# A change to a kernel

A Trainium2 kernel in Tile for eight cores. Each change is traced through the code before it is run; then its result is given, and at the end why.

## The inputs

From the reference program:

~~~python
D_MODEL = 1024
BATCH = 1
SEQ = 1024
DEPTH = 1
CHUNK = 64
POOL_WIDTH = 512
POOL_WINDOWS = (2, 4, 8, 16)
POOL_GROUPS = len(POOL_WINDOWS)
POOL_GROUP_DIM = POOL_WIDTH // POOL_GROUPS
HEAD_DIM = 64
N_Q_HEADS = 8
N_KV_HEADS = 2
GQA_GROUP = N_Q_HEADS // N_KV_HEADS
WINDOW = 128
WINDOW_CHUNKS = WINDOW // CHUNK
ROPE_THETA = 500000.0
ROT_DIM = HEAD_DIM // 4
Q_WIDTH = N_Q_HEADS * HEAD_DIM
KV_WIDTH = N_KV_HEADS * HEAD_DIM
IN_WIDTH = POOL_WIDTH + Q_WIDTH + 2 * KV_WIDTH + 2 * D_MODEL
SPLITS = (POOL_WIDTH,
          POOL_WIDTH + Q_WIDTH,
          POOL_WIDTH + Q_WIDTH + KV_WIDTH,
          POOL_WIDTH + Q_WIDTH + 2 * KV_WIDTH,
          POOL_WIDTH + Q_WIDTH + 2 * KV_WIDTH + D_MODEL)
PEER_HEADS = 8
PEER_QDIM = 256
PEER_HALF = PEER_QDIM // 2
N_KEYS = 128
N_EXPERTS = N_KEYS * N_KEYS
PEER_TOPK = 16
PEER_BLOCK = 128
EPS = 1e-6
kernel_name = "chunk_causal_pool_swa_peer_hybrid"
_drawn_inputs = setup_float32
def setup_float32(seed: int = 0) -> dict:
    key = jax.random.key(0)
    ks = jax.random.split(key, 17)
    f32 = jnp.float32
    n = lambda k, shape: jax.random.normal(k, shape, f32)
    return {
        "x": n(ks[0], (BATCH, SEQ, D_MODEL)),
        "g_mix": 1.0 + 0.02 * n(ks[1], (DEPTH, D_MODEL)),
        "w_in": n(ks[2], (DEPTH, D_MODEL, IN_WIDTH)) * D_MODEL ** -0.5,
        "w_pool_grp": n(ks[3], (DEPTH, POOL_GROUPS, POOL_GROUP_DIM, POOL_GROUP_DIM)) * POOL_GROUP_DIM ** -0.5,
        "pool_scale": 1.0 + 0.02 * n(ks[4], (DEPTH, POOL_WIDTH)),
        "attn_sinks": 0.5 * n(ks[5], (DEPTH, N_Q_HEADS)),
        "w_branch_pool": n(ks[6], (DEPTH, POOL_WIDTH, D_MODEL)) * POOL_WIDTH ** -0.5,
        "w_branch_attn": n(ks[7], (DEPTH, Q_WIDTH, D_MODEL)) * Q_WIDTH ** -0.5,
        "w_out": n(ks[8], (DEPTH, D_MODEL, D_MODEL)) * D_MODEL ** -0.5,
        "g_ffn": 1.0 + 0.02 * n(ks[9], (DEPTH, D_MODEL)),
        "w_peer_q": n(ks[10], (DEPTH, D_MODEL, PEER_HEADS * PEER_QDIM)) * D_MODEL ** -0.5,
        "peer_keys_1": n(ks[11], (DEPTH, N_KEYS, PEER_HALF)) * PEER_HALF ** -0.5,
        "peer_keys_2": n(ks[12], (DEPTH, N_KEYS, PEER_HALF)) * PEER_HALF ** -0.5,
        "expert_down": n(ks[13], (DEPTH, N_EXPERTS, D_MODEL)) * D_MODEL ** -0.5,
        "expert_up": n(ks[14], (DEPTH, N_EXPERTS, D_MODEL)) * PEER_HEADS ** -0.5,
        "g_final": 1.0 + 0.02 * n(ks[15], (D_MODEL,)),
    }
def setup_float32(seed=0):
    import zlib
    import numpy as np
    out = dict(_drawn_inputs(seed))
    spreads = {}
    factors = {'g_mix': 2.83, 'pool_scale': 9.47, 'attn_sinks': 64.0, 'g_final': 23.536, 'g_ffn': 22.391}
    for name, (base, spread) in spreads.items():
        noise = np.random.default_rng([zlib.crc32(name.encode()), seed]).standard_normal(out[name].shape)
        drawn = base * np.exp(spread * noise) if base else spread * noise
        out[name] = __import__('jax').numpy.asarray(drawn.astype(out[name].dtype))
    for name, factor in factors.items():
        out[name] = (out[name] * factor).astype(out[name].dtype)
    return out
def setup_inputs():
    return {k: jnp.asarray(v).astype(jnp.bfloat16) for k, v in setup_float32(0).items()}
~~~

## The kernel

This version passes the check below. Parts that the changes do not touch are left out, as marked.

~~~python
import numpy as np
import ml_dtypes
import concourse.bass as bass
import concourse.tile as tile
from concourse import mybir
BF = mybir.dt.bfloat16
F32 = mybir.dt.float32
I32 = mybir.dt.int32
ACTF = mybir.ActivationFunctionType
ALU = mybir.AluOpType
AX = mybir.AxisListType
CORES = ("core_a", "core_b", "hbm")
GROUPS = [list(range(8))]
CAND = [(0, 1, 16), (1, 2, 8), (2, 3, 5), (3, 4, 4), (4, 5, 3), (5, 8, 2), (8, 16, 1)]
NCAND = sum((a1 - a0) * nb for a0, a1, nb in CAND)
def input_shard_spec():
    return {
        "expert_down": (None, CORES, None),
        "expert_up": (None, CORES, None),
        "w_peer_q": (None, None, CORES),
    }
def _tables():
# ... lines 23 to 46 left out
    sel = np.zeros((128, 2, 32), np.float32)
# ... lines 48 to 59 left out
class _Mem:
    def __init__(self, pool, ranges):
        self.pool = pool
        self.free = [[a * 1024, b * 1024] for a, b in ranges]
    def tile(self, shape, dtype, name, at=None):
        n = int(np.prod(shape[1:])) * (2 if dtype == BF else 4)
        n = (n + 31) // 32 * 32
        if at is None:
            for r in self.free:
                if r[1] - r[0] >= n:
                    off = r[0]
                    r[0] += n
                    break
            else:
                raise ValueError(f"no room for {name}: {n}")
        else:
            off = int(at * 1024)
        return self.pool.tile(shape, dtype, name=name, offset=off)
def kernel(tc, ins, outs):
# ... lines 79 to 91 left out
    sy, ve, sc, pe, gp = nc.sync, nc.vector, nc.scalar, nc.tensor, nc.gpsimd
# ... lines 93 to 98 left out
    with ExitStack() as top:
        cp = top.enter_context(tc.tile_pool(name="const", bufs=1))
        def load(t, src, eng=sy):
            eng.dma_start(out=t, in_=src)
        tps = top.enter_context(tc.tile_pool(name="tps", bufs=2, space=bass.MemoryType.PSUM))
        ps = pps = top.enter_context(tc.tile_pool(name="ps", bufs=3, space=bass.MemoryType.PSUM))
        pb = top.enter_context(tc.tile_pool(name="pb", bufs=3, space=bass.MemoryType.PSUM))
        mp = top.enter_context(tc.tile_pool(name="mem", bufs=1))
        pp = _Mem(mp, [(132, 160)])
        pl = _Mem(mp, [(116, 132), (160, 188)])
        x_own = cp.tile([128, 1024], BF, name="x_own")
        x_win = pp.tile([128, 1024], BF, name="x_win")
        w_qkv = pp.tile([128, 8, 768], BF, name="w_qkv", at=64)
        idb = cp.tile([128, 128], BF, name="idb")
# ... lines 113 to 120 left out
        rope_o = pp.tile([128, 32], F32, name="rope_o")
        rope_w = pp.tile([64, 32], F32, name="rope_w")
        vecs = pp.tile([12, 128], BF, name="vecs")
        load(vecs[0:8], ins["g_mix"][0].rearrange("(k p) -> k p", p=128), gp)
        load(vecs[8:12], ins["pool_scale"][0].rearrange("(k p) -> k p", p=128), gp)
        g_ffn = pl.tile([128, 1024], BF, name="g_ffn")
        ones = cp.tile([1, 128], BF, name="ones")
        load(g_ffn[0:1], ins["g_ffn"][0:1, :], gp)
        gp.memset(ones[:], 1.0)
        sk_all = pp.tile([128, 8], BF, name="sk_all")
# ... lines 131 to 133 left out
        maskr = pp.tile([128, 64], BF, name="maskr")
        load(maskr[:], mask_d[bass.ds(pid, 1), :].to_broadcast((128, 64)))
        w_p = pp.tile([128, 8, 512], BF, name="w_p", at=76)
        for k2 in range(4):
            load(w_p[:, 2 * k2:2 * k2 + 2], w_in[:, 2 * k2:2 * k2 + 2, 0:512])
        w_gp = pp.tile([128, 8, 1024], BF, name="w_gp", at=32)
        load(w_gp[:, :, 0:512], w_in[:, :, 1280:1792])
        w_grp = pl.tile([128, 4, 128], BF, name="w_grp")
        band = pl.tile([128, 4, 128], BF, name="band")
        bandh = pl.tile([128, 4, 128], BF, name="bandh")
# ... lines 144 to 148 left out
        w_ga = pp.tile([128, 8, 1024], BF, name="w_ga", at=48)
        load(w_ga[:, :, 0:512], w_in[:, :, 2304:2816])
        load(w_ga[:, :, 512:1024], w_in[:, :, 2816:3328])
        w_bp = pp.tile([128, 4, 1024], BF, name="w_bp", at=84)
        w_ba = pp.tile([128, 4, 1024], BF, name="w_ba", at=92)
        wba = ins["w_branch_attn"][0].rearrange("(g j d) n -> g d j n", g=2, j=4)
        for hf in range(2):
# ... lines 156 to 159 left out
        w_out = pp.tile([128, 8, 1024], BF, name="w_out", at=100)
# ... lines 161 to 163 left out
        kb = cp.tile([128, 2, 128], BF, name="kb")
        load(kb[:, 0], ins["peer_keys_1"][0])
        load(kb[:, 1], ins["peer_keys_2"][0])
        wq = pp.tile([128, 8, 256], BF, name="wq", at=0)
        load(wq[:], ins["w_peer_q"][0].rearrange("(p k) n -> p k n", k=8))
        D = [pp.tile([128, 4, 1024], BF, name=f"D{q}", at=32 + 8 * q) for q in range(4)]
        def load_d(q, qa=range(4)):
            dq = ins["expert_down"][0][512 * q:512 * q + 512].rearrange("(g i) n -> i g n", i=32)
            for a in qa:
                load(D[q][32 * a:32 * a + 32].rearrange("p b (g n) -> p (b g) n", n=256), dq[:, :, 256 * a:256 * a + 256])
        load_d(0)
        load_d(1, range(1))
        cslot = cp.tile([128, NCAND], I32, name="cslot")
        sinkt = pp.tile([128, 2, 2, 2], BF, name="sinkt")
        for j2 in range(2):
            rw = slice(64 * j2, 64 * j2 + 64)
            for c in range(2):
                gp.tensor_copy(sinkt[rw, :, c], sk_all[rw].rearrange("p (g jp j2) -> p j2 g jp", g=2, jp=2)[:, j2])
        iota_k = cp.tile([128, 128], I32, name="iota_k")
        gp.iota(iota_k[:], pattern=[[1, 128]], base=0, channel_multiplier=0)
        iota_e = cp.tile([128, 128, 16], BF, name="iota_e")
        gp.tensor_copy(iota_e[:], iota_k[:].unsqueeze(2).to_broadcast((128, 128, 16)))
        nhalf = cp.tile([128, 2], F32, name="nhalf")
        gp.memset(nhalf[:], -0.5)
        wu = cp.tile([128, 256], BF, name="wu")
        ve.memset(wu[:], 0.0)
        def warm(n):
            wu_ps = pb.tile([128, 256], F32, name="wu_ps", tag="pb")
            for _ in range(n):
                pe.matmul(wu_ps[:], lhsT=wu[:, 0:128], rhs=wu[:], start=True, stop=True)
        top.enter_context(tc.manual_schedule(engines={mybir.EngineType.PE}))
        warm(21)
        def rstd(r, ss, p0=0, ss2=None):
            ve.tensor_scalar(out=r, in0=ss, scalar1=1e-6 if ss2 is None else ss2, scalar2=None if ss2 is None else 1e-6,
                             op0=ALU.add, op1=ALU.bypass if ss2 is None else ALU.add)
            gp.tensor_tensor(out=r, in0=r, in1=nhalf[p0:p0 + r.shape[0], 0:r.shape[1]], op=ALU.pow)
        def rstd_sc(r, ss, base):
            sc.activation(r, ss, ACTF.Sqrt, bias=base)
            ve.reciprocal(r, r)
        def mean_sq(junk, x, acc):
            sc.activation(junk, x, ACTF.Square, scale=1.0 / 32, accum_out=acc)
        junk = pl.tile([128, 1024], F32, name="junk")
        hT = pp.tile([128, 8, 192], BF, name="hT")
        gT = pp.tile([128, 12], F32, name="gT")
        tpv = tps.tile([128, 8, 128], BF, name="tp", tag="tp")
# ... lines 209 to 211 left out
        for hf in range(2):
            ks = slice(4 * hf, 4 * hf + 4)
            tp1 = tps.tile([128, 8, 128], BF, name="tp", tag="tp")
# ... lines 215 to 219 left out
        tp2 = tps.tile([128, 8, 128], BF, name="tp", tag="tp")
        for k in range(8):
            pe.transpose(tp2[:, k, 0:64], x_win[0:64, 128 * k:128 * k + 128], idb[0:64, 0:64])
        ve.tensor_tensor(out=hT[:, :, 0:64], in0=tp2[:, :, 0:64],
                         in1=gT[:, 0:8].unsqueeze(2).to_broadcast((128, 8, 64)), op=ALU.mult)
        ssx = pp.tile([128, 2], F32, name="ssx")
        r2 = pp.tile([128, 2], F32, name="r2")
# ... lines 227 to 229 left out
        rh = pp.tile([128, 1], F32, name="rh")
        ve.tensor_scalar(out=rh[:], in0=r2[:, 0:1], scalar1=0.5, scalar2=None, op0=ALU.mult)
        r_o, r_w = r2[:, 0:1], r2[:, 1:2]
        def mm8(ps, lo, hi, w, c0, c1):
            for k in range(8):
                pe.matmul(ps, lhsT=hT[:, k, lo:hi], rhs=w[:, k, c0:c1], start=(k == 0), stop=(k == 7))
        q_ps = pps.tile([128, 512], F32, name="q_ps", tag="ps")
        kv_ps = pps.tile([128, 512], F32, name="kv_ps", tag="ps")
        kvw_ps = pps.tile([128, 512], F32, name="kvw_ps", tag="ps")
# ... lines 239 to 243 left out
        q_sb = pp.tile([128, 4, 2, 64], BF, name="q_sb")
        k_sb = pp.tile([128, 2, 64], BF, name="k_sb")
        kw_sb = pp.tile([64, 2, 64], BF, name="kw_sb")
        v_own = pp.tile([128, 128], BF, name="v_own")
        v_win = pp.tile([128, 128], BF, name="v_win")
        def rope(ps, nh, n, tab, r, tag):
            a = pl.tile([n, nh, 16], F32, name="ra_" + tag)
            b = pl.tile([n, nh, 16], F32, name="rb_" + tag)
            bc = lambda lo, hi: tab[:, lo:hi].unsqueeze(1).to_broadcast((n, nh, hi - lo))
            for o, i, lo, hi in ((a[:], ps[:, :, 0:16], 0, 16), (b[:, :, 0:8], ps[:, :, 8:16], 16, 24),
                                 (b[:, :, 8:16], ps[:, :, 0:8], 24, 32)):
                ve.scalar_tensor_tensor(out=o, in0=i, scalar=r, in1=bc(lo, hi), op0=ALU.mult, op1=ALU.mult)
            return a, b
# ... lines 257 to 266 left out
        ve.tensor_tensor(out=k_sb[:, :, 0:16], in0=a[:], in1=b[:], op=ALU.add)
        sc.mul(kw_sb[:, :, 16:64], kvw[:, :, 16:64], r_w[0:64])
        a, b = rope(kvw, 2, 64, rope_w[:], r_w[0:64], "kw")
        ve.tensor_tensor(out=kw_sb[:, :, 0:16], in0=a[:], in1=b[:], op=ALU.add)
        sc.mul(v_own[:], kv_ps[:, 128:256], r_o)
        sc.mul(v_win[:], kvw_ps[:, 128:256], r_w)
        pw_ps = pb.tile([128, 512], F32, name="pw_ps", tag="pb")
        p_ps = pb.tile([128, 512], F32, name="p_ps", tag="pb")
        def pool_mm(ks):
            for k in ks:
                pe.matmul(pw_ps[:], lhsT=hT[:, k, 0:128], rhs=w_p[:, k], start=(k == 0), stop=(k == 7))
                pe.matmul(p_ps[:], lhsT=hT[:, k, 64:192], rhs=w_p[:, k], start=(k == 0), stop=(k == 7))
        ths = {}
        def gate(nm, hf, w):
            g_ps = pps.tile([128, 512], F32, name="g_ps", tag="ps")
            mm8(g_ps[:], 64, 192, w, 512 * hf, 512 * hf + 512)
            th = ths[nm, hf] = pl.tile([128, 512], F32, name=f"th_{nm}{hf}")
            return lambda: sc.activation(th[:], g_ps[:], ACTF.Tanh, scale=rh[:])
        pool_mm(range(8))
        qT = pp.tile([128, 2, 4, 64], BF, name="qT")
        kT = pp.tile([128, 192], BF, name="kT")
        tp3 = tps.tile([128, 8, 128], BF, name="tp", tag="tp")
# ... lines 289 to 292 left out
        p_hi = pp.tile([128, 512], BF, name="p_hi")
        p_lo = pp.tile([128, 512], BF, name="p_lo")
        pw_hi = pp.tile([128, 512], BF, name="pw_hi")
        pw_lo = pp.tile([128, 512], BF, name="pw_lo")
# ... lines 297 to 301 left out
        ve.scalar_tensor_tensor(out=p_lo[:], in0=p_ps[:], scalar=r_o, in1=p_hi[:], op0=ALU.mult, op1=ALU.subtract)
        ve.scalar_tensor_tensor(out=pw_lo[:], in0=pw_ps[:], scalar=r_w, in1=pw_hi[:], op0=ALU.mult,
                                op1=ALU.subtract)
        gate("gp", 0, w_gp)()
        exps = pp.tile([128, 8, 128], BF, name="exps")
        mx = pp.tile([128, 8], F32, name="mx")
        negm = pp.tile([128, 8], F32, name="negm")
        rs = pp.tile([128, 8], F32, name="rs")
        es = pp.tile([128, 8], F32, name="es")
        rinv = pp.tile([128, 8], F32, name="rinv")
        PT = pp.tile([128, 8, 128], BF, name="PT")
# ... lines 313 to 315 left out
        for g in range(2):
            h4 = slice(4 * g, 4 * g + 4)
            s_ps = pps.tile([128, 2, 2, 128], F32, name="s_ps", tag="ps")
# ... lines 319 to 330 left out
        def expo(g):
            h4 = slice(4 * g, 4 * g + 4)
            for bk in range(4 * g, 4 * g + 4):
                sc.activation(exps[:, bk], s_pss[g][:, bk // 2 % 2, bk % 2], ACTF.Exp, bias=negm[:, bk:bk + 1],
                              scale=0.125, accum_out=rs[:, bk:bk + 1])
            sc.activation(es[:, h4], es[:, h4], ACTF.Exp)
        def norm(g):
            h4 = slice(4 * g, 4 * g + 4)
            ve.tensor_tensor(out=rs[:, h4], in0=rs[:, h4], in1=es[:, h4], op=ALU.add)
            ve.reciprocal(rinv[:, h4], rs[:, h4])
            ve.tensor_tensor(out=exps[:, h4], in0=exps[:, h4], in1=rinv[:, h4].unsqueeze(2).to_broadcast((128, 4, 128)),
                             op=ALU.mult)
        pl_ps = pb.tile([128, 4, 128], F32, name="pl_ps", tag="pb")
# ... lines 344 to 349 left out
        pl_hi = pp.tile([128, 4, 128], BF, name="pl_hi")
        pl_lo = pp.tile([128, 4, 128], BF, name="pl_lo")
        sc.copy(pl_hi[:], pl_ps[:])
        ve.tensor_tensor(out=pl_lo[:], in0=pl_ps[:], in1=pl_hi[:], op=ALU.subtract)
        gb_pss = []
        for hf in range(2):
            gb_pss.append(pb.tile([128, 512], F32, name="gb_ps", tag="pb"))
# ... lines 357 to 359 left out
        yg_ps = pb.tile([128, 4, 128], F32, name="yg_ps", tag="pb")
# ... lines 361 to 363 left out
        yg = pp.tile([128, 4, 128], F32, name="yg")
        yg_hi = pp.tile([128, 4, 128], BF, name="yg_hi")
        yg_lo = pp.tile([128, 4, 128], BF, name="yg_lo")
        expo(1)
        norm(0)
        ve.tensor_tensor(out=yg[:], in0=yg_ps[:], in1=psc.unsqueeze(2).to_broadcast((128, 4, 128)), op=ALU.mult)
# ... lines 370 to 372 left out
        ve.tensor_tensor(out=yg_lo[:], in0=yg[:], in1=yg_hi[:], op=ALU.subtract)
        for hf in range(2):
            sc.copy(g_ffn[:, 512 * hf:512 * hf + 512], gb_pss[hf][:])
        gate("ga", 0, w_ga)()
        tp4 = tps.tile([128, 8, 128], BF, name="tp", tag="tp")
# ... lines 378 to 381 left out
        a_ps = pb.tile([128, 4, 128], F32, name="a_ps", tag="pb")
# ... lines 383 to 389 left out
        aT = pp.tile([128, 4, 128], BF, name="aT")
        ve.tensor_copy(aT[:], a_ps[:])
        m_sb = pl.tile([128, 1024], BF, name="m_sb")
        mT = pl.tile([128, 8, 128], BF, name="mT")
        def branch(hf, lhs, w):
            ps_ = pb.tile([128, 512], F32, name="br_ps", tag="pb")
            n = 0
            for g in range(4):
                for l in lhs:
                    pe.matmul(ps_[:], lhsT=l[:, g], rhs=w[:, g, 512 * hf:512 * hf + 512], start=(n == 0),
                              stop=(n == 4 * len(lhs) - 1))
                    n += 1
            return ps_
        def gated(nm, hf, y_ps):
            th = ths[nm, hf]
            ve.scalar_tensor_tensor(out=th[:], in0=th[:], scalar=1.0, in1=y_ps[:], op0=ALU.add, op1=ALU.mult)
        def merge(hf):
            cs = slice(512 * hf, 512 * hf + 512)
            ve.tensor_tensor(out=m_sb[:, cs], in0=ths["gp", hf][:], in1=ths["ga", hf][:], op=ALU.add)
        def merge_t(hf):
            tp5 = tps.tile([128, 8, 128], BF, name="tp", tag="tp")
            ks = slice(4 * hf, 4 * hf + 4)
            for k in range(4 * hf, 4 * hf + 4):
                pe.transpose(tp5[:, k], m_sb[:, 128 * k:128 * k + 128], idb[:])
            if hf == 0:
                sc.mul(mT[:, ks], tp5[:, ks], 0.5)
            else:
                ve.tensor_scalar(out=mT[:, ks], in0=tp5[:, ks], scalar1=0.5, scalar2=None, op0=ALU.mult)
# ... lines 418 to 424 left out
        x1 = cp.tile([128, 1024], F32, name="x1")
        ssf = pl.tile([128, 3], F32, name="ssf")
        r_f = cp.tile([128, 1], F32, name="r_f")
        oc = [slice(0, 512), slice(512, 768), slice(768, 1024)]
        o_pss = [pps.tile([128, 512], F32, name="o_ps", tag="ps") for _ in oc]
# ... lines 430 to 432 left out
        root = cp.tile([128, 1], F32, name="root")
        sc.activation(root[:], rh[:], ACTF.Sqrt)
        def out_mm(i, ks):
            for k in ks:
                pe.matmul(o_ps[i], lhsT=mT[:, k], rhs=w_out[:, k, oc[i]], start=False, stop=(k == 7))
# ... lines 438 to 445 left out
        hf32 = pl.tile([128, 1024], F32, name="hf32")
        hb = pl.tile([128, 1024], BF, name="hb")
        h_T = cp.tile([128, 8, 128], BF, name="h_T")
        def gain_f(i):
            ve.tensor_tensor(out=hf32[:, oc[i]], in0=o_ps[i], in1=g_ffn[:, oc[i]], op=ALU.mult)
# ... lines 451 to 453 left out
        ve.tensor_scalar(out=ssf[:, 0:1], in0=ssf[:, 0:1], scalar1=ssf[:, 1:2], scalar2=1e-6, op0=ALU.add, op1=ALU.add)
        gain_f(1)
        rstd_sc(r_f[:], ssf[:, 2:3], ssf[:, 0:1])
        ve.scalar_tensor_tensor(out=hb[:, oc[2]], in0=o_ps[2], scalar=r_f[:], in1=g_ffn[:, oc[2]], op0=ALU.mult, op1=ALU.mult)
        ve.tensor_scalar(out=hb[:, 0:256], in0=hf32[:, 0:256], scalar1=r_f[:], scalar2=None, op0=ALU.mult)
        sc.mul(hb[:, 256:768], hf32[:, 256:768], r_f[:])
        for hf in range(2):
            tp6 = tps.tile([128, 8, 128], BF, name="tp", tag="tp")
            for k in range(4):
                pe.transpose(tp6[:, k], hb[:].rearrange("t (p k) -> t k p", k=8)[:, 4 * hf + k], idb[:])
            for q2 in range(2):
                (ve.tensor_copy, sc.copy)[hf](h_T[:, 4 * hf + 2 * q2:4 * hf + 2 * q2 + 2], tp6[:, 2 * q2:2 * q2 + 2])
        for i in range(3):
            sc.copy(x1[:, oc[i]], o_ps[i])
        ep = _Mem(mp, [(184, 189)])
        hA = ep.tile([128, 8, 8, 128], BF, name="hA", at=64)
        GrP = [ep.tile([128, 2, 8, 16, 16], BF, name=f"GrP{g}", at=(80, 88, 132, 140)[g]) for g in range(4)]
        Gr = [GrP[j // 2][:, j % 2] for j in range(8)]
        Yr = {j: ep.tile([128, 1024], BF, name=f"Yr{j}", at=144 + 2 * j) for j in (6, 7)}
        YQ = [ep.tile([128, 8, 256], BF, name=f"YQ{g}", at=(96, 148, 152)[g]) for g in range(3)]
        Or = hA[:].rearrange("p r k t -> p r (k t)")
        up_src = ins["expert_up"][0].rearrange("(e p) d -> p e d", p=128)
        cc = top.enter_context(tc.collective(
            replica_groups=GROUPS, sems=19,
            shared_outs=[hA[:]] + [t[:] for t in GrP] + [t[:] for t in YQ] + [Yr[6][:], Yr[7][:]]))
        sh, sx, sg, sY, sO = cc.sems[0:4], cc.sems[4], cc.sems[5:7], cc.sems[7:14], cc.sems[14:19]
        for qk in range(4):
            kh = slice(2 * qk, 2 * qk + 2)
            cc.remote_dma_broadcast_einops(hA[:, :, kh], h_T[:, kh], remote_sem=sh[qk], repeat="R p k t -> S p R k t")
        for q, qa in ((1, range(1, 4)), (2, range(4)), (3, range(4))):
            for a in qa:
                gp.tensor_copy(D[q][32 * a:32 * a + 1, 0, 0:8], h_T[32 * a:32 * a + 1, 0, 0:8])
            load_d(q, qa)
        g_fin = cp.tile([128, 1024], BF, name="g_fin")
        sel = cp.tile([128, 2, 32], BF, name="sel")
        load(g_fin[:], ins["g_final"][:].unsqueeze(0).to_broadcast((128, 1024)))
        load(sel[:], sel_d[:, :, :])
        load(cslot[:], cslot_d[:, :])
        kT2 = ep.tile([128, 2, 128], BF, name="kT2")
        tpk = tps.tile([128, 8, 128], BF, name="tp", tag="tp")
# ... lines 494 to 496 left out
        PEO = mybir.EngineType.PE
        acts = [ep.tile([128, 4, 8, 128], BF, name=f"act{q}", at=100 + 8 * q) for q in range(4)]
        dTs = {}
        top.enter_context(tc.manual_schedule(engines={PEO, mybir.EngineType.DVE, mybir.EngineType.Activation}))
        def down_t(e):
            dTs[e] = ep.tile([128, 8, 128], BF, name=f"dT{e}", at=108 + 2 * e if e < 4 else 16 + 2 * (e % 6) if e % 6 < 4 else 172 + 2 * (e % 6))
            ve.transpose(out=dTs[e][:].rearrange("p k (g i) -> p g k i", g=4),
                         in_=D[e // 4][:, e % 4].rearrange("p (g j k) -> p g k j", g=4, k=8))
        aps = {}
        def down_mm(e, hf, ks=range(8)):
            if ks[0] == 0:
                aps[0] = ps.tile([128, 4, 128], F32, name="ac_ps", tag="ps")
            for k in ks:
                pe.matmul(aps[0][:], lhsT=dTs[e][:, k], rhs=hA[:, 4 * hf:4 * hf + 4, k], start=(k == 0), stop=(k == 7))
            if ks[-1] == 7:
                sc.activation(acts[e // 4][:, e % 4, 4 * hf:4 * hf + 4], aps[0][:], ACTF.Gelu_apprx_tanh)
        AB = {}
        def onehot(j, step):
            tt = slice(16 * j, 16 * j + 16)
            bc = lambda i: slots[:, i, tt].unsqueeze(1).to_broadcast((128, 128, 16))
            if step == 0:
                AB[j] = [ep.tile([128, 128, 16], BF, name=f"{n}{j}", at=a[j % 2])
                         for n, a in (("A", (160, 24)), ("B", (164, 28)), ("Gs", (168, 172)))]
            A, B, _ = AB[j]
# ... lines 521 to 526 left out
        def gmat(j, q):
            A, B, Gs = AB[j]
            g_ps = pb.tile([128, 4, 128], F32, name="gg_ps", tag="pb")
            for t in range(4):
                pe.matmul(g_ps[:, t], lhsT=B[:, :, 4 * q + t], rhs=A[:, :, 4 * q + t], start=True, stop=True)
            sc.copy(Gs[:, :, 4 * q:4 * q + 4].rearrange("p i t -> p t i"), g_ps[:])
            if q == 3:
                cc.remote_dma_broadcast_einops(Gr[j], Gs[:], remote_sem=sg[j // 4], rearrange="R p (S i) t -> S p R i t",
                                               sizes={"i": 16})
        for e in range(5):
            down_t(e)
        sp = ep.tile([128, 16, 128], F32, name="sp", at=124)
        qh = ep.tile([128, 2, 1024], BF, name="qh", at=116)
        ql = ep.tile([128, 2, 1024], BF, name="ql", at=120)
        warm(12)
        q_pss = [(ps, pb)[i % 2].tile([128, 512], F32, name="pq_ps", tag=("ps", "pb")[i % 2]) for i in range(4)]
        for kh in range(4):
            cc.wait_inc(sh[kh], 16, acquire=[hA[:, :, 2 * kh:2 * kh + 2]])
            for th_ in range(2):
                for f in range(2):
# ... lines 547 to 554 left out
        v16 = ep.tile([128, 16, 16], F32, name="v16")
        def top16(dst, src, cols):
            for c in cols:
                ve.max(out=dst[:, c, 0:8], in_=src[:, c])
            for c in cols:
                ve.match_replace(out=src[:, c], in_to_replace=dst[:, c, 0:8], in_values=src[:, c], imm_value=-3e38)
            for c in cols:
                ve.max(out=dst[:, c, 8:16], in_=src[:, c])
        def scores(t2):
            s_ps = pb.tile([128, 4, 128], F32, name="ps_ps", tag="pb")
            for i in range(4):
                tk, f = 2 * t2 + i // 2, i % 2
                ts_ = slice(128 * tk, 128 * tk + 128)
                pe.matmul(s_ps[:, i], lhsT=qh[:, f, ts_], rhs=kT2[:, f], start=True, stop=False)
                pe.matmul(s_ps[:, i], lhsT=ql[:, f, ts_], rhs=kT2[:, f], start=False, stop=True)
            for i in range(4):
                ve.scalar_tensor_tensor(
                    out=sp[:, 4 * t2 + i].bitcast(I32), in0=s_ps[:, i].bitcast(I32), scalar=-128,
                    in1=iota_k[:], op0=ALU.bitwise_and, op1=ALU.bitwise_or)
            top16(v16, sp, range(4 * t2, 4 * t2 + 4))
        res = {}
        def select():
            ii = ep.tile([128, 16, 16], I32, name="ii", at=4)
            ve.tensor_scalar(out=ii[:], in0=v16[:].bitcast(I32), scalar1=127, scalar2=None, op0=ALU.bitwise_and)
            i16x = ep.tile([128, 2, 16, 8, 16], BF, name="i16x", at=116)
            iv = ii[:].rearrange("p (h f) a -> p f a h", f=2)
            for f in range(2):
                gp.tensor_copy(i16x[:, f], iv[:, f].unsqueeze(3).to_broadcast((128, 16, 8, 16)))
            cand = ep.tile([128, 8, NCAND], F32, name="cand", at=5)
            vv = v16[:].rearrange("p (h f) a -> p f h a", f=2)
            k0 = 0
            for a0, a1, nb in CAND:
                na = a1 - a0
                o = cand[:, :, k0:k0 + na * nb].rearrange("p h (a b) -> p h a b", b=nb)
                i0 = vv[:, 0, :, a0:a1].unsqueeze(3).to_broadcast((128, 8, na, nb))
                i1 = vv[:, 1, :, 0:nb].unsqueeze(2).to_broadcast((128, 8, na, nb))
                ve.tensor_tensor(out=o, in0=i0, in1=i1, op=ALU.add)
                k0 += na * nb
            ve.scalar_tensor_tensor(
                out=cand[:].bitcast(I32), in0=cand[:].bitcast(I32), scalar=-256,
                in1=cslot[:].unsqueeze(1).to_broadcast((128, 8, NCAND)), op0=ALU.bitwise_and, op1=ALU.bitwise_or)
            t16 = ep.tile([128, 8, 16], F32, name="t16")
            top16(t16, cand, range(8))
            gt = res["gt"] = ep.tile([128, 8, 16], F32, name="gt", at=3)
            ve.tensor_tensor(out=gt[:], in0=t16[:], in1=t16[:, :, 0:1].to_broadcast((128, 8, 16)), op=ALU.subtract)
            ab_i = ep.tile([128, 2, 128], I32, name="ab_i", at=6.625)
            ab = ep.tile([128, 2, 128], BF, name="ab")
            tf = t16[:].rearrange("p h k -> p (h k)").bitcast(I32)
            ve.tensor_scalar(out=ab_i[:, 0], in0=tf, scalar1=4, scalar2=15, op0=ALU.logical_shift_right, op1=ALU.bitwise_and)
            ve.tensor_scalar(out=ab_i[:, 1], in0=tf, scalar1=15, scalar2=None, op0=ALU.bitwise_and)
            ve.tensor_copy(ab[:], ab_i[:])
            iota_a = ep.tile([128, 16, 128], BF, name="iota_a", at=176)
            gp.tensor_copy(iota_a[:], iota_k[:, 0:16].unsqueeze(2).to_broadcast((128, 16, 128)))
            eq = res["eq"] = ep.tile([128, 2, 16, 128], BF, name="eq", at=160)
            for f in range(2):
                ve.tensor_tensor(out=eq[:, f], in0=ab[:, f].unsqueeze(1).to_broadcast((128, 16, 128)),
                                 in1=iota_a[:], op=ALU.is_equal)
            ve.tensor_tensor(out=eq[:], in0=eq[:], in1=i16x[:].rearrange("p f a h k -> p f a (h k)"), op=ALU.mult)
            for n in (8, 4, 2, 1):
                ve.tensor_tensor(out=eq[:, :, 0:n], in0=eq[:, :, 0:n], in1=eq[:, :, n:2 * n], op=ALU.add)
        def gates():
            gt = res["gt"]
            sc.activation(gt[:], gt[:], ACTF.Exp)
            gs = ep.tile([128, 8], F32, name="gs")
            gb = res["gb"] = ep.tile([128, 128], BF, name="gb")
            ve.tensor_reduce(out=gs[:], in_=gt[:], op=ALU.add, axis=AX.X)
            ve.reciprocal(gs[:], gs[:])
            ve.tensor_tensor(out=gb[:].rearrange("p (h k) -> p h k", k=16), in0=gt[:],
                             in1=gs[:].unsqueeze(2).to_broadcast((128, 8, 16)), op=ALU.mult)
        up = [ep.tile([128, 4, 1024], BF, name=f"up{q}", at=8 * q) for q in range(2)]
        def load_up(q):
            if q > 1:
                up.append(ep.tile([128, 4, 1024], BF, name=f"up{q}", at=32 + 8 * q))
            load(up[q][:], up_src[:, 4 * q:4 * q + 4])
        def send_slots():
            eq, gb = res["eq"], res["gb"]
            tps1 = tps.tile([128, 8, 128], BF, name="tp", tag="tp")
            pe.transpose(tps1[:, 0], eq[:, 0, 0], idb[:])
            pe.transpose(tps1[:, 1], eq[:, 1, 0], idb[:])
            pe.transpose(tps1[:, 2], gb[:], idb[:])
            mine = ep.tile([128, 3, 128], BF, name="mine")
            sc.copy(mine[:], tps1[:, 0:3])
            cc.remote_dma_broadcast_einops(Yr[7][:, 0:384], mine[:].rearrange("p i t -> p (i t)"), remote_sem=sx,
                                           rearrange="R (S a) n -> S (R a) n", sizes={"a": 16})
        slots = Yr[7][:, 0:384].rearrange("p (i t) -> p i t", i=3)
        load_up(1)
        gsteps = 0
        for step in range(64):
# ... lines 643 to 646 left out
            if step == 3:
                for t in range(5, 8):
# ... lines 649 to 652 left out
            if step == 30:
                send_slots()
                for t in range(8, 12):
                    down_t(t)
                cc.wait_inc(sx, 16, acquire=[Yr[7][:, 0:384]])
                load_up(0)
                for st in (0, 2, 1):
# ... lines 660 to 674 left out
        Wt, Yt = {}, {}
        xh, xl = ep.tile([128, 1024], BF, name="xh", at=160), ep.tile([128, 1024], BF, name="xl", at=162)
        sc.copy(xh[:], x1[:])
        sc.activation(root[:], r_f[:], ACTF.Sqrt)
        gp.tensor_tensor(out=xl[:], in0=x1[:], in1=xh[:], op=ALU.subtract)
        def weight(j):
            if j % 4 == 0:
                cc.wait_inc(sg[j // 4], 64, acquire=[t[:] for t in GrP[j // 2:j // 2 + 2]])
            W = Wt[j] = ep.tile([128, 16, 8, 16], BF, name=f"W{j}", at=32 + 4 * (j % 2))
            for q in range(4):
                es_ = slice(4 * q, 4 * q + 4)
                ve.tensor_tensor(out=W[:, es_], in0=acts[q][:, :, :, 16 * j:16 * j + 16],
                                 in1=Gr[j][:, :, es_].rearrange("p r i t -> p i r t"), op=ALU.mult)
        parts = [slice(512, 1024), slice(256, 512), slice(0, 256)]
        def up_mm(j, hf, es=range(16)):
            if hf == 0:
                Yt[j] = ep.tile([128, 1024], BF, name=f"Y{j}", at=40 + 2 * (j % 2))
            cs = parts[hf] if j == 7 else slice(512 * hf, 512 * hf + 512)
            n = cs.stop - cs.start
            if es[0] == 0:
                yps[0] = ps.tile([128, 512], F32, name="y_ps", tag="ps")
            for e in es:
                pe.matmul(yps[0][:, 0:n], lhsT=Wt[j][:, e].rearrange("p r t -> p (r t)"), rhs=up[e // 4][:, e % 4, cs],
                          start=(e == 0), stop=(e == 15))
            if es[-1] != 15:
                return
            sc.copy(Yt[j][:, cs], yps[0][:, 0:n])
            if j == 7:
                cc.remote_dma_broadcast_einops(Yr[j][:, cs], Yt[j][:, cs], remote_sem=sY[4 + hf],
                                               rearrange="R (S a) n -> S (R a) n", sizes={"a": 16})
            elif j == 6 and hf == 1:
                cc.remote_dma_broadcast_einops(Yr[j][:], Yt[j][:], remote_sem=sY[3], rearrange="R (S a) n -> S (R a) n",
                                               sizes={"a": 16})
            elif j < 6:
                for q in (2 * hf, 2 * hf + 1):
                    p0 = 32 * q + 16 * (j % 2)
                    cc.remote_dma_broadcast_einops(YQ[j // 2][p0:p0 + 16], Yt[j][:, 256 * q:256 * q + 256],
                                                   remote_sem=sY[j // 2], rearrange="R (S a) n -> S a R n", sizes={"a": 16})
        yps, fin = [None], {"x": (xh, xl)}
        x1q = ep.tile([128, 3, 256], F32, name="x1q", at=16)
        gq = ep.tile([128, 256], BF, name="gq", at=19)
        for q in range(4):
            qp = slice(32 * q, 32 * q + 32)
            load(gq[qp], ins["g_final"][256 * q:256 * q + 256].unsqueeze(0).to_broadcast((32, 256)))
            for g in range(3):
                load(x1q[qp, g], x1[32 * g:32 * g + 32, 256 * q:256 * q + 256])
        def finish_pair(g):
            t4 = ep.tile([128, 4, 256], F32, name=f"t4{g}", at=44)
            xg = ep.tile([128, 256], F32, name=f"xq{g}", at=164)
            ob = ep.tile([128, 256], BF, name=f"oq{g}", at=176 + 0.5 * g)
            ss = cp.tile([128, 8], F32, name="ssq", tag="ssq", bufs=2)
            fin[g, 0] = xg, ob, ss
            cc.wait_inc(sY[g], 128, acquire=[YQ[g][:]])
            ve.tensor_tensor(out=t4[:], in0=YQ[g][:, 0:4], in1=YQ[g][:, 4:8], op=ALU.add)
            ve.tensor_tensor(out=t4[:, 0:2], in0=t4[:, 0:2], in1=t4[:, 2:4], op=ALU.add)
            ve.tensor_tensor(out=t4[:, 0], in0=t4[:, 0], in1=t4[:, 1], op=ALU.add)
            ve.tensor_tensor(out=t4[:, 0], in0=t4[:, 0], in1=x1q[:, g], op=ALU.add)
            mean_sq(ob[:], t4[:, 0], ss[:, 0:1])
            ve.tensor_tensor(out=xg[:], in0=t4[:, 0], in1=gq[:], op=ALU.mult)
            lo = slice(0, 32)
            for q in range(1, 4):
                gp.tensor_copy(ss[lo, q:q + 1], ss[32 * q:32 * q + 32, 0:1])
            for q in range(1, 4):
                gp.tensor_tensor(out=ss[lo, 4:5], in0=ss[lo, 0:1] if q == 1 else ss[lo, 4:5], in1=ss[lo, q:q + 1], op=ALU.add)
            gp.tensor_scalar(out=ss[lo, 4:5], in0=ss[lo, 4:5], scalar1=1e-6, scalar2=None, op0=ALU.add)
            gp.tensor_tensor(out=ss[lo, 5:6], in0=ss[lo, 4:5], in1=nhalf[lo, 0:1], op=ALU.pow)
            for q in range(1, 4):
                gp.tensor_copy(ss[32 * q:32 * q + 32, 5:6], ss[lo, 5:6])
        def scale_pair(g):
            xg, ob, ss = fin[g, 0]
            sc.mul(ob[:], xg[:], ss[:, 5:6])
            for q in range(4):
                cc.remote_dma_broadcast_einops(Or[32 * g:32 * g + 32, :, 256 * q:256 * q + 256], ob[32 * q:32 * q + 32],
                                               remote_sem=sO[g // 2], repeat="R p n -> S p R n")
        def finish(g, js):
            rows = slice(32 * g, 32 * g + 32)
            key = js[-1]
            xo = ep.tile([128, 1024], F32, name=f"xo{key}", at=44)
            xg = ep.tile([128, 1024], F32, name=f"xg{key}", at=164)
            ob = ep.tile([128, 1024], BF, name=f"ob{key}", at=176 + 2 * (key % 4 // 2) if key != 7 else 168)
            ss = cp.tile([128, 3], F32, name="ss", tag="ss", bufs=2)
            fin[key] = xg, ob, ss
            f_pss = []
            for hf in range(2):
                cs = slice(512 * hf, 512 * hf + 512)
                f_pss.append(pb.tile([128, 512], F32, name="fi_ps", tag="pb"))
                for jj in js:
                    if hf == 0 and jj == js[0]:
                        cc.wait_inc(sY[jj // 2], 16 * len(js), acquire=[Yr[jx][:] for jx in js])
                    pe.matmul(f_pss[hf][rows], lhsT=sel[:, jj % 2], rhs=Yr[jj][:, cs], start=(jj == js[0]),
                              stop=(jj == js[-1]))
                ve.tensor_tensor(out=xo[rows, cs], in0=f_pss[hf][rows], in1=x1[rows, cs], op=ALU.add)
            for hf in range(2):
                cs = slice(512 * hf, 512 * hf + 512)
                mean_sq(ob[rows, cs], xo[rows, cs], ss[rows, hf:hf + 1])
                ve.tensor_tensor(out=xg[rows, cs], in0=xo[rows, cs], in1=g_fin[rows, cs], op=ALU.mult)
        def finish7():
            rows = slice(96, 128)
            xg = ep.tile([128, 1024], F32, name="xg7", at=168)
            ob = ep.tile([128, 1024], BF, name="ob7", at=172)
            ss = cp.tile([128, 4], F32, name="ss7")
            f_pss = [(ps, pb, pb)[i].tile([128, 512], F32, name="fi_ps", tag=("ps", "pb", "pb")[i]) for i in range(3)]
            fs = [f_pss[i][rows, 0:c.stop - c.start] for i, c in enumerate(parts)]
            def gain(i):
                ve.tensor_tensor(out=xg[rows, parts[i]], in0=fs[i], in1=g_fin[rows, parts[i]], op=ALU.mult)
            for i, c in enumerate(parts):
                if i:
                    yield
                cc.wait_inc(sY[4 + i], 16, acquire=[Yr[7][:, c]])
                for n in range(2):
                    pe.matmul(fs[i], lhsT=idb[:, rows], rhs=fin["x"][n][:, c], start=(n == 0), stop=False)
                pe.matmul(fs[i], lhsT=sel[:, 1], rhs=Yr[7][:, c], start=False, stop=True)
                mean_sq(ob[rows, c], fs[i], ss[rows, i:i + 1])
                if i < 2:
                    gain(i)
            ve.tensor_scalar(out=ss[rows, 0:1], in0=ss[rows, 0:1], scalar1=ss[rows, 1:2], scalar2=1e-6,
                             op0=ALU.add, op1=ALU.add)
            rstd_sc(ss[rows, 3:4], ss[rows, 2:3], ss[rows, 0:1])
            ca, cb = slice(0, 256), slice(256, 1024)
            ve.scalar_tensor_tensor(out=ob[rows, 0:256], in0=fs[2], scalar=ss[rows, 3:4], in1=g_fin[rows, 0:256],
                                    op0=ALU.mult, op1=ALU.mult)
            ve.tensor_scalar(out=ob[rows, 256:512], in0=xg[rows, 256:512], scalar1=ss[rows, 3:4], scalar2=None, op0=ALU.mult)
            sc.mul(ob[rows, 512:1024], xg[rows, 512:1024], ss[rows, 3:4])
            ar = slice(112, 128)
            for i, c in enumerate((ca, cb)):
                cc.remote_dma_broadcast_einops(Or[ar, :, c], ob[ar, c], remote_sem=sO[3 + i], repeat="R p n -> S p R n")
            for i, c in enumerate((ca, cb)):
                cc.wait_inc(sO[3 + i], 16, acquire=[Or[ar, :, c]])
                load(out_v[ar, :, c], Or[ar, :, c])
        def scale(g, js):
            rows = slice(32 * g, 32 * g + 32)
            key = js[-1]
            xg, ob, ss = fin[key]
            rstd(ss[rows, 2:3], ss[rows, 0:1], 32 * g, ss[rows, 1:2])
            ve.tensor_scalar(out=ob[rows, 0:576], in0=xg[rows, 0:576], scalar1=ss[rows, 2:3], scalar2=None, op0=ALU.mult)
            sc.mul(ob[rows, 576:1024], xg[rows, 576:1024], ss[rows, 2:3])
            ar = slice(16 * js[0], 16 * js[-1] + 16)
            cc.remote_dma_broadcast_einops(Or[ar], ob[ar], remote_sem=sO[2],
                                           repeat="R p n -> S p R n")
        out_v = out[:, :].rearrange("(r a) n -> a r n", r=8)
        def store(lo, hi, i):
            ar = slice(16 * lo, 16 * hi)
            cc.wait_inc(sO[i], (128, 64, 16)[i], acquire=[Or[ar]])
            load(out_v[ar], Or[ar])
        weight(0)
        for j in range(7):
# ... lines 821 to 825 left out
            if j >= 2 and j % 2 == 0:
                scale_pair(j // 2 - 1)
            if j == 5:
                store(0, 4, 0)
        last = finish7()
        up_mm(7, 0, range(11))
        finish(3, (6,))
        up_mm(7, 0, range(11, 16))
        scale(3, (6,))
# ... lines 835 to 843 left out
~~~

## The check

Each version is built for the chip and then run in the instruction-level simulator with its race detector on. The run must end, and the outputs must be finite and agree with the reference within bounds. A version can fail by a data race, a semaphore race, a deadlock, NaN or inf, wrong values, a read of memory that it has not written, or a refusal by the build. The simulator fills memory that was never written with NaN and refuses most reads of bytes that still belong to an earlier tile. Tile gives a tile its slot at its first write; tiles of one tag take their slots in the order in which the code first writes them, while other ready work may be reordered; a deadlock over slots is found when the kernel is built.

## Change 1, to the kernel above

~~~diff
--- before.py
+++ after.py
@@ -172,7 +172,6 @@
             for a in qa:
                 load(D[q][32 * a:32 * a + 32].rearrange("p b (g n) -> p (b g) n", n=256), dq[:, :, 256 * a:256 * a + 256])
         load_d(0)
-        load_d(1, range(1))
         cslot = cp.tile([128, NCAND], I32, name="cslot")
         sinkt = pp.tile([128, 2, 2, 2], BF, name="sinkt")
         for j2 in range(2):
@@ -457,33 +456,32 @@
         ve.scalar_tensor_tensor(out=hb[:, oc[2]], in0=o_ps[2], scalar=r_f[:], in1=g_ffn[:, oc[2]], op0=ALU.mult, op1=ALU.mult)
         ve.tensor_scalar(out=hb[:, 0:256], in0=hf32[:, 0:256], scalar1=r_f[:], scalar2=None, op0=ALU.mult)
         sc.mul(hb[:, 256:768], hf32[:, 256:768], r_f[:])
-        for hf in range(2):
-            tp6 = tps.tile([128, 8, 128], BF, name="tp", tag="tp")
-            for k in range(4):
-                pe.transpose(tp6[:, k], hb[:].rearrange("t (p k) -> t k p", k=8)[:, 4 * hf + k], idb[:])
-            for q2 in range(2):
-                (ve.tensor_copy, sc.copy)[hf](h_T[:, 4 * hf + 2 * q2:4 * hf + 2 * q2 + 2], tp6[:, 2 * q2:2 * q2 + 2])
+        for q2 in range(4):
+            tp6 = (tps, pb)[q2 % 2].tile([128, 8, 128], BF, name="tp", tag=("tp", "pb")[q2 % 2])
+            for k in range(2):
+                pe.transpose(tp6[:, k], hb[:].rearrange("t (p k) -> t k p", k=8)[:, 2 * q2 + k], idb[:])
+            (ve.tensor_copy, sc.copy)[q2 % 2](h_T[:, 2 * q2:2 * q2 + 2], tp6[:, 0:2])
         for i in range(3):
             sc.copy(x1[:, oc[i]], o_ps[i])
         ep = _Mem(mp, [(184, 189)])
         hA = ep.tile([128, 8, 8, 128], BF, name="hA", at=64)
         GrP = [ep.tile([128, 2, 8, 16, 16], BF, name=f"GrP{g}", at=(80, 88, 132, 140)[g]) for g in range(4)]
         Gr = [GrP[j // 2][:, j % 2] for j in range(8)]
-        Yr = {j: ep.tile([128, 1024], BF, name=f"Yr{j}", at=144 + 2 * j) for j in (6, 7)}
-        YQ = [ep.tile([128, 8, 256], BF, name=f"YQ{g}", at=(96, 148, 152)[g]) for g in range(3)]
+        Yr = {7: ep.tile([128, 1024], BF, name="Yr7", at=158)}
+        YQ = [ep.tile([128, 8, 256], BF, name=f"YQ{g}", at=(96, 148, 152, 180)[g]) for g in range(4)]
         Or = hA[:].rearrange("p r k t -> p r (k t)")
         up_src = ins["expert_up"][0].rearrange("(e p) d -> p e d", p=128)
         cc = top.enter_context(tc.collective(
             replica_groups=GROUPS, sems=19,
-            shared_outs=[hA[:]] + [t[:] for t in GrP] + [t[:] for t in YQ] + [Yr[6][:], Yr[7][:]]))
+            shared_outs=[hA[:]] + [t[:] for t in GrP] + [t[:] for t in YQ] + [Yr[7][:]]))
         sh, sx, sg, sY, sO = cc.sems[0:4], cc.sems[4], cc.sems[5:7], cc.sems[7:14], cc.sems[14:19]
         for qk in range(4):
             kh = slice(2 * qk, 2 * qk + 2)
             cc.remote_dma_broadcast_einops(hA[:, :, kh], h_T[:, kh], remote_sem=sh[qk], repeat="R p k t -> S p R k t")
-        for q, qa in ((1, range(1, 4)), (2, range(4)), (3, range(4))):
-            for a in qa:
+        for q in range(1, 4):
+            for a in range(4):
                 gp.tensor_copy(D[q][32 * a:32 * a + 1, 0, 0:8], h_T[32 * a:32 * a + 1, 0, 0:8])
-            load_d(q, qa)
+            load_d(q)
         g_fin = cp.tile([128, 1024], BF, name="g_fin")
         sel = cp.tile([128, 2, 32], BF, name="sel")
         load(g_fin[:], ins["g_final"][:].unsqueeze(0).to_broadcast((128, 1024)))
@@ -499,7 +497,7 @@
         dTs = {}
         top.enter_context(tc.manual_schedule(engines={PEO, mybir.EngineType.DVE, mybir.EngineType.Activation}))
         def down_t(e):
-            dTs[e] = ep.tile([128, 8, 128], BF, name=f"dT{e}", at=108 + 2 * e if e < 4 else 16 + 2 * (e % 6) if e % 6 < 4 else 172 + 2 * (e % 6))
+            dTs[e] = ep.tile([128, 8, 128], BF, name=f"dT{e}", at=108 + 2 * e if e < 4 else 16 + 2 * (e % 6) if e % 6 < 4 else 116 + 2 * (e % 6))
             ve.transpose(out=dTs[e][:].rearrange("p k (g i) -> p g k i", g=4),
                          in_=D[e // 4][:, e % 4].rearrange("p (g j k) -> p g k j", g=4, k=8))
         aps = {}
@@ -533,7 +531,7 @@
             if q == 3:
                 cc.remote_dma_broadcast_einops(Gr[j], Gs[:], remote_sem=sg[j // 4], rearrange="R p (S i) t -> S p R i t",
                                                sizes={"i": 16})
-        for e in range(5):
+        for e in range(4):
             down_t(e)
         sp = ep.tile([128, 16, 128], F32, name="sp", at=124)
         qh = ep.tile([128, 2, 1024], BF, name="qh", at=116)
@@ -645,7 +643,7 @@
             if step < 4:
                 scores(step)
             if step == 3:
-                for t in range(5, 8):
+                for t in range(4, 8):
                     down_t(t)
                 select()
             if step == 20:
@@ -702,21 +700,19 @@
             if j == 7:
                 cc.remote_dma_broadcast_einops(Yr[j][:, cs], Yt[j][:, cs], remote_sem=sY[4 + hf],
                                                rearrange="R (S a) n -> S (R a) n", sizes={"a": 16})
-            elif j == 6 and hf == 1:
-                cc.remote_dma_broadcast_einops(Yr[j][:], Yt[j][:], remote_sem=sY[3], rearrange="R (S a) n -> S (R a) n",
-                                               sizes={"a": 16})
-            elif j < 6:
+            else:
                 for q in (2 * hf, 2 * hf + 1):
                     p0 = 32 * q + 16 * (j % 2)
                     cc.remote_dma_broadcast_einops(YQ[j // 2][p0:p0 + 16], Yt[j][:, 256 * q:256 * q + 256],
                                                    remote_sem=sY[j // 2], rearrange="R (S a) n -> S a R n", sizes={"a": 16})
         yps, fin = [None], {"x": (xh, xl)}
-        x1q = ep.tile([128, 3, 256], F32, name="x1q", at=16)
-        gq = ep.tile([128, 256], BF, name="gq", at=19)
+        x1q = ep.tile([128, 4, 256], F32, name="x1q", at=16)
+        gq = ep.tile([128, 256], BF, name="gq", at=20)
+        gp.memset(YQ[3][:], 0.0)
         for q in range(4):
             qp = slice(32 * q, 32 * q + 32)
             load(gq[qp], ins["g_final"][256 * q:256 * q + 256].unsqueeze(0).to_broadcast((32, 256)))
-            for g in range(3):
+            for g in range(4):
                 load(x1q[qp, g], x1[32 * g:32 * g + 32, 256 * q:256 * q + 256])
         def finish_pair(g):
             t4 = ep.tile([128, 4, 256], F32, name=f"t4{g}", at=44)
@@ -724,7 +720,7 @@
             ob = ep.tile([128, 256], BF, name=f"oq{g}", at=176 + 0.5 * g)
             ss = cp.tile([128, 8], F32, name="ssq", tag="ssq", bufs=2)
             fin[g, 0] = xg, ob, ss
-            cc.wait_inc(sY[g], 128, acquire=[YQ[g][:]])
+            cc.wait_inc(sY[g], 128 if g < 3 else 64, acquire=[YQ[g][:]])
             ve.tensor_tensor(out=t4[:], in0=YQ[g][:, 0:4], in1=YQ[g][:, 4:8], op=ALU.add)
             ve.tensor_tensor(out=t4[:, 0:2], in0=t4[:, 0:2], in1=t4[:, 2:4], op=ALU.add)
             ve.tensor_tensor(out=t4[:, 0], in0=t4[:, 0], in1=t4[:, 1], op=ALU.add)
@@ -744,30 +740,9 @@
             xg, ob, ss = fin[g, 0]
             sc.mul(ob[:], xg[:], ss[:, 5:6])
             for q in range(4):
-                cc.remote_dma_broadcast_einops(Or[32 * g:32 * g + 32, :, 256 * q:256 * q + 256], ob[32 * q:32 * q + 32],
-                                               remote_sem=sO[g // 2], repeat="R p n -> S p R n")
-        def finish(g, js):
-            rows = slice(32 * g, 32 * g + 32)
-            key = js[-1]
-            xo = ep.tile([128, 1024], F32, name=f"xo{key}", at=44)
-            xg = ep.tile([128, 1024], F32, name=f"xg{key}", at=164)
-            ob = ep.tile([128, 1024], BF, name=f"ob{key}", at=176 + 2 * (key % 4 // 2) if key != 7 else 168)
-            ss = cp.tile([128, 3], F32, name="ss", tag="ss", bufs=2)
-            fin[key] = xg, ob, ss
-            f_pss = []
-            for hf in range(2):
-                cs = slice(512 * hf, 512 * hf + 512)
-                f_pss.append(pb.tile([128, 512], F32, name="fi_ps", tag="pb"))
-                for jj in js:
-                    if hf == 0 and jj == js[0]:
-                        cc.wait_inc(sY[jj // 2], 16 * len(js), acquire=[Yr[jx][:] for jx in js])
-                    pe.matmul(f_pss[hf][rows], lhsT=sel[:, jj % 2], rhs=Yr[jj][:, cs], start=(jj == js[0]),
-                              stop=(jj == js[-1]))
-                ve.tensor_tensor(out=xo[rows, cs], in0=f_pss[hf][rows], in1=x1[rows, cs], op=ALU.add)
-            for hf in range(2):
-                cs = slice(512 * hf, 512 * hf + 512)
-                mean_sq(ob[rows, cs], xo[rows, cs], ss[rows, hf:hf + 1])
-                ve.tensor_tensor(out=xg[rows, cs], in0=xo[rows, cs], in1=g_fin[rows, cs], op=ALU.mult)
+                n = 32 if g < 3 else 16
+                cc.remote_dma_broadcast_einops(Or[32 * g:32 * g + n, :, 256 * q:256 * q + 256], ob[32 * q:32 * q + n],
+                                               remote_sem=sO[(0, 0, 1, 2)[g]], repeat="R p n -> S p R n")
         def finish7():
             rows = slice(96, 128)
             xg = ep.tile([128, 1024], F32, name="xg7", at=168)
@@ -800,21 +775,11 @@
                 cc.remote_dma_broadcast_einops(Or[ar, :, c], ob[ar, c], remote_sem=sO[3 + i], repeat="R p n -> S p R n")
             for i, c in enumerate((ca, cb)):
                 cc.wait_inc(sO[3 + i], 16, acquire=[Or[ar, :, c]])
-                load(out_v[ar, :, c], Or[ar, :, c])
-        def scale(g, js):
-            rows = slice(32 * g, 32 * g + 32)
-            key = js[-1]
-            xg, ob, ss = fin[key]
-            rstd(ss[rows, 2:3], ss[rows, 0:1], 32 * g, ss[rows, 1:2])
-            ve.tensor_scalar(out=ob[rows, 0:576], in0=xg[rows, 0:576], scalar1=ss[rows, 2:3], scalar2=None, op0=ALU.mult)
-            sc.mul(ob[rows, 576:1024], xg[rows, 576:1024], ss[rows, 2:3])
-            ar = slice(16 * js[0], 16 * js[-1] + 16)
-            cc.remote_dma_broadcast_einops(Or[ar], ob[ar], remote_sem=sO[2],
-                                           repeat="R p n -> S p R n")
+                load(out_v[ar, :, c], Or[ar, :, c], (sc, sy)[i])
         out_v = out[:, :].rearrange("(r a) n -> a r n", r=8)
         def store(lo, hi, i):
             ar = slice(16 * lo, 16 * hi)
-            cc.wait_inc(sO[i], (128, 64, 16)[i], acquire=[Or[ar]])
+            cc.wait_inc(sO[i], (128, 64, 64)[i], acquire=[Or[ar]])
             load(out_v[ar], Or[ar])
         weight(0)
         for j in range(7):
@@ -829,9 +794,9 @@
                 store(0, 4, 0)
         last = finish7()
         up_mm(7, 0, range(11))
-        finish(3, (6,))
+        finish_pair(3)
         up_mm(7, 0, range(11, 16))
-        scale(3, (6,))
+        scale_pair(3)
         store(4, 6, 1)
         up_mm(7, 1)
         up_mm(7, 2, range(8))
~~~

### Trace

1. The hunks, in order.
- Early `load_d(1, range(1))` removed: D[1] is first written later.
- h_T transposes: four `tp6` tiles, alternating `tps`/"tp" and `pb`/"pb".
- Yr6 goes; YQ[3] arrives at 180 and joins `shared_outs`. The D loads become full loops.
- dT for e%6 of 4 or 5 moves from 180/182 to 124/126.
- `down_t(4)` moves from before the scores to step 3.
- Y6 goes to YQ[3] in four sends on sY[3].
- x1q grows to four groups, gq moves to 20, and `gp.memset(YQ[3][:], 0.0)` is added.
- `finish_pair` waits for 64 at g=3. `scale_pair` sends 16 rows on sO[2] at g=3. `finish` and `scale` are deleted.
- One final store moves to the ACT queue, the sO[2] wait becomes 64, and the calls become `finish_pair(3)` and `scale_pair(3)`.

2. D[1]. Is any quarter unloaded? `for q in range(1, 4): for a in range(4)` writes a stub into row 32a, then `load_d(q)` loads all four quarters. The stub and the DMA overlap, and Tile orders that write pair. The first read is `down_t(4)` at step 3, after the loads in code. D[0] is still loaded early for dT0 to dT3. Complete.

3. tp6. Shape [128,8,128] in BF is 2048 bytes, one bank. Banks are 2+3+3 = 8, unchanged.
- q2=0 (tps, DVE copy) writes k 0,1; q2=1 (pb, ACT) 2,3; q2=2 4,5; q2=3 6,7. Each copy reads `tp6[:, 0:2]`, just the two planes written.
- The three `o_ps` tiles sit in `ps`, not `pb`, so the x1 copies that follow hold no slot that tp6 needs. The earlier pb tiles `br_ps` are consumed by `gated` before the o_ps chain.
- Each transpose writes whole aligned 4-byte words (128 two-byte elements), which the Trainium skill's PSUM page accepts. ACT and DVE may read bf16 there.

4. dT4 at 124. Does it tread on sp? sp is 16·128·4 = 8192 bytes, 124 to 132, and `top16` in `scores(0..3)` works in it. `down_t(4)` now follows `scores(3)` on DVE, whose order is manual, and `select()` reads v16, not sp. The move from `range(5)` to `range(4)` is what keeps dT4 off live sp. qh and ql end at 124, and i16x is 116 to 124.
- dT10/dT11 reuse 124/126 at step 30. They need the matmuls of e=4 and e=5; 64 steps over 16 experts suggest those are around steps 16 to 23, though the calls are partly left out.
- acts[3] is also 124 to 132, first written at e=12. With experts taken in order, dT10 and dT11 have been read by then. The rotating slots at 16 to 22 already require expert order, since dT12 replaces dT6. No cycle shows.

5. YQ[3] at 180 to 184 (8·256·2 = 4096 bytes). Who else is there? dT4, 5, 10 and 11 left it. iota_a is 176 to 180, and `ep`'s free range starts at 184. Early `pl` tiles come from 116 to 132 first, then 160 upward; some allocations are left out. Earlier owners would need release before a write, as for the other shared tiles.

6. Bytes of YQ[3]. Y6 uses p0 = 32q, rows 32q to 32q+15. `finish_pair(3)` reads all 128 partitions, so rows 32q+16 to 32q+31 would be unwritten. The memset covers all of them with zero. Those rows then hold x1 rows 112 to 127 without Y: finite, and not sent, because `n = 16` limits both `Or[96:112]` and `ob[32q:32q+16]`. Row pairing holds: x1q row 32q+a holds x1 row 96+a, columns of quarter q, for a below 16.

7. Can a peer's Y6 land before the local memset and be erased? The memset covers rows 0 to 15 too, so order matters.
- It is traced before all Y sends. A peer's Y6 is copied by ACT after that peer's earlier ACT work; if the left-out loop lines place finish_pair(0) before that, as `scale_pair(j // 2 - 1)` at j=2 implies, its `mean_sq` needs sY[0] at 128.
- That count needs this core's Y0 and Y1 sends, traced after the memset, with a whole weight and matmul phase between.
- What this data chain does not prove is memset completion before those sends: the issuing engine of the send is not printed, and the Trainium skill's GPSIMD page says consecutive Pool instructions are no barrier between cores. The collective also has ready signals that peers await; whether the signal for a YQ[3] send follows the memset is builder behaviour not printed.
The distance is large, but the formal edge remains unproved here.

8. Semaphore counts. Before, sY[g] 128 stood for 2 j × 4 quarters = 8 broadcasts, thus 16 each. For g=3, j=6 alone gives 4 × 16 = 64, matching the wait. sY[3] has no other sender; j=7 uses sY[4..6].
- sO[0] gets g=0,1: 8 × 16 = 128. sO[1] gets g=2: 64. sO[2] gets g=3: 64, matching the tuple `(128, 64, 64)`. sO[3] and sO[4] stay at 16.

9. Slots of `finish_pair(3)`. t43 at 44 follows t42; xq3 at 164 to 165 follows xq2, whose reader `scale_pair(2)` runs at j=6, earlier. oq3 is 177.5 to 178, clear of oq2 and of YQ[3]. "ssq" has two slots: g=3 takes that of g=1, released after `scale_pair(1)` at j=4.
- x1q is 4096 bytes, 16 to 20, and gq is 20 to 20.5. dT12 to dT15 held 16 to 24, and the loads wait for their reads. up[1] ends at 16 and odd-j A starts at 24.

10. Deleted code. `finish` used the two pb `fi_ps` tiles and Yr[6]; `finish7` uses only `sel[:, 1]`, Yr[7], xh and xl, all still written. Remaining printed lines name neither `finish(` nor Yr[6]; the tail of the driver is left out but untouched.
- The four sends replace one 96:112 broadcast and cover 4 × 256 columns.

11. End-of-kernel queues. `(sc, sy)[i]` issues a plain SBUF to DRAM DMA from ACT, a legal HWDGE queue. ACT reaches it after its own `sc.mul` and the sends, so peers' sO[3] increments do not depend on it. `mean_sq` of `finish_pair(3)` sits on ACT ahead of the Y7 copies for parts 1 and 2, but it needs only Y6, which every core sent before. No cross-core cycle.

12. Numerics. Y6 was summed over the eight cores by a sel matmul in fp32; now it is bf16 inputs added in fp32, as for groups 0 to 2. Gain, mean square and power −0.5 are the same quantities: accumulators with scale 1/32 sum across four quarters on rows 0 to 31.

13. Weighing. Counts, slots, row maps and the dT move all agree. The riskiest access is the memset of YQ[3] against remote writes. It is traced ahead of every Y send, and peers' Y6 appears to depend on those sends, so erasure is unlikely; a detector that finds no edge would call it a data race. The forecast is a pass, with that race as the main alternative.

Verdict before the run: it passes the check (chance of passing: 71 in 100).

### Result

The version passed the check.

## Why change 1 passed

A near version deadlocked:

~~~text
concourse.bass_interp.DeadlockException: Deadlock detected!
Tile dT4_885 (needed by I-886, InstStreamTranspose from kernel.py::501) is waiting for a slot of tag 'offset=184320 bytes=2048 bufs=1 align_bytes=32' of pool 'mem' (bufs=1); live tiles on the bytes of that tag's free slots: YQ3_641.
Tile up2_1143 (needed by I-1144, InstDMACopy from kernel.py::102) is waiting for a slot of tag 'offset=49152 bytes=8192 bufs=1 align_bytes=32' of pool 'mem' (bufs=1); all of that tag's slots are held by D2_176.
[cut]
~~~

From that version to this one:

~~~diff
--- before.py
+++ after.py
@@ -498,5 +498,5 @@
         top.enter_context(tc.manual_schedule(engines={PEO, mybir.EngineType.DVE, mybir.EngineType.Activation}))
         def down_t(e):
-            dTs[e] = ep.tile([128, 8, 128], BF, name=f"dT{e}", at=108 + 2 * e if e < 4 else 16 + 2 * (e % 6) if e % 6 < 4 else 172 + 2 * (e % 6))
+            dTs[e] = ep.tile([128, 8, 128], BF, name=f"dT{e}", at=108 + 2 * e if e < 4 else 16 + 2 * (e % 6) if e % 6 < 4 else 116 + 2 * (e % 6))
             ve.transpose(out=dTs[e][:].rearrange("p k (g i) -> p g k i", g=4),
                          in_=D[e // 4][:, e % 4].rearrange("p (g j k) -> p g k j", g=4, k=8))
~~~

The weakest place is the ground taken by YQ[3]: 4096 bytes at 180, so 180 to 184. With `172 + 2 * (e % 6)`, dT4 sits at 180·1024 = 184320, the offset in the message, and dT5 at 182. The message names YQ3_641 as the live tile there.

YQ3 cannot be released until `finish_pair(3)` has read it. That read needs the Y6 sends, which need acts, and so the matmuls on dT4. This is a cycle. The up2 line likely follows from it: 49152 is 48·1024, held by D2, whose transposes stand behind dT4 on manually scheduled DVE.

How YQ3 became live so early is not printed: likely the `shared_outs` registration, or the memset run early.

The changed line, `116 + 2 * (e % 6)`, puts dT4 and dT10 at 124, dT5 and dT11 at 126. There sp (124 to 132) is finished, because `down_t(4)` now follows `scores(3)`, and acts[3] (124 to 132) starts at e=12.

The unchanged kernel has no tile printed at 180 to 184 that must outlive dT. The deciding rule, one live tile per bytes, comes from the message; the addresses come from the code. The failure is found while building, so no program reaches a chip.

The trace in hindsight. Right. Step 5 came nearest: "dT4, 5, 10 and 11 left it"; it never drew the slot cycle that leaving avoids.

False: step 4, "keeps dT4 off live sp": under `range(5)` dT4 is written before sp, so sp would be the one waiting. Step 10, "uses only `sel[:, 1]`, Yr[7], xh and xl": `finish7` also reads `idb` and `g_fin`, both still written. True but incomplete: step 11, "ahead of the Y7 copies for parts 1 and 2", since it precedes part 0's copy too, which comes at e=15 in the second call.

Steps 4, 7 and 10 leaned on left-out lines; step 7 also on unprinted builder signals. The pass shows no race reported on the YQ[3] memset and no slot cycle in this build.

To carry over. When a change gives a long-lived receive buffer a fixed address, list every rotating tile whose computed offset falls in its bytes. Check that each can be written and released without waiting for that buffer's last reader.
